# A change to a kernel

A Trainium2 kernel in Tile for eight cores. Each change is traced through the code before it is run; then its result is given, and at the end why.

## The inputs

From the reference program:

~~~python
D_MODEL = 1024
BATCH = 1
SEQ = 256
DEPTH = 1
MIX_WIDTH = D_MODEL
MOBA_HEAD_DIM = 64
MOBA_WIDTH = MIX_WIDTH // 2
MOBA_HEADS = MOBA_WIDTH // MOBA_HEAD_DIM
MOBA_BLOCK = 256
MOBA_TOPK = 3
MOBA_Q_CHUNK = 64
GDN_HEAD_DIM = 128
GDN_WIDTH = MIX_WIDTH - MOBA_WIDTH
GDN_HEADS = GDN_WIDTH // GDN_HEAD_DIM
GDN_CONV = 4
GDN_CHUNK = 64
N_GROUPS = 4
EXPERTS_PER_GROUP = 8
EXPERT_TOPK = 2
EXPERT_FF = D_MODEL // 4
RMS_EPS = 1e-6
IN_SPLITS = (MOBA_WIDTH, MOBA_WIDTH, MOBA_WIDTH, 3 * GDN_WIDTH, GDN_WIDTH, GDN_HEADS, GDN_HEADS)
IN_PROJ_WIDTH = 3 * MOBA_WIDTH + 4 * GDN_WIDTH + 2 * GDN_HEADS
kernel_name = 'hybrid_moba_gdn_hmoe'
_drawn_inputs = setup_float32
def setup_float32(seed: int = 0) -> dict:
    key = jax.random.key(0)
    ks = jax.random.split(key, 16)
    f32 = jnp.float32
    D = D_MODEL
    x = jax.random.normal(ks[0], (BATCH, SEQ, D), f32)
    attn_norm = 1.0 + 0.02 * jax.random.normal(ks[1], (DEPTH, D), f32)
    w_in = jax.random.normal(ks[2], (DEPTH, D, IN_PROJ_WIDTH), f32) * D ** -0.5
    conv_w = jax.random.normal(ks[3], (DEPTH, GDN_CONV, 3 * GDN_WIDTH), f32) * GDN_CONV ** -0.5
    A_log = jnp.log(jax.random.uniform(ks[4], (DEPTH, GDN_HEADS), f32, 1.0, 16.0))
    dt = jnp.exp(jax.random.uniform(ks[5], (DEPTH, GDN_HEADS), f32, np.log(1e-3), np.log(1e-1)))
    dt_bias = dt + jnp.log(-jnp.expm1(-dt))
    gdn_norm = 1.0 + 0.02 * jax.random.normal(ks[6], (DEPTH, GDN_HEAD_DIM), f32)
    w_out = jax.random.normal(ks[7], (DEPTH, MIX_WIDTH, D), f32) * MIX_WIDTH ** -0.5
    ffn_norm = 1.0 + 0.02 * jax.random.normal(ks[8], (DEPTH, D), f32)
    w_group = jax.random.normal(ks[9], (DEPTH, D, N_GROUPS), f32) * D ** -0.5
    w_router = jax.random.normal(ks[10], (DEPTH, D, N_GROUPS * EXPERTS_PER_GROUP), f32) * D ** -0.5
    w_gate = jax.random.normal(ks[11], (DEPTH, N_GROUPS, EXPERTS_PER_GROUP, D, EXPERT_FF), f32) * D ** -0.5
    w_up = jax.random.normal(ks[12], (DEPTH, N_GROUPS, EXPERTS_PER_GROUP, D, EXPERT_FF), f32) * D ** -0.5
    w_down = jax.random.normal(ks[13], (DEPTH, N_GROUPS, EXPERTS_PER_GROUP, EXPERT_FF, D), f32) * EXPERT_FF ** -0.5
    final_norm = 1.0 + 0.02 * jax.random.normal(ks[14], (D,), f32)
    return {'x': x, 'attn_norm': attn_norm, 'w_in': w_in, 'conv_w': conv_w, 'A_log': A_log,
            'dt_bias': dt_bias, 'gdn_norm': gdn_norm, 'w_out': w_out, 'ffn_norm': ffn_norm,
            'w_group': w_group, 'w_router': w_router, 'w_gate': w_gate, 'w_up': w_up,
            'w_down': w_down, 'final_norm': final_norm}
def setup_float32(seed=0):
    import zlib
    import numpy as np
    out = dict(_drawn_inputs(seed))
    spreads = {}
    factors = {'gdn_norm': 3.486, 'final_norm': 8.219, 'ffn_norm': 3.303}
    for name, (base, spread) in spreads.items():
        noise = np.random.default_rng([zlib.crc32(name.encode()), seed]).standard_normal(out[name].shape)
        drawn = base * np.exp(spread * noise) if base else spread * noise
        out[name] = __import__('jax').numpy.asarray(drawn.astype(out[name].dtype))
    for name, factor in factors.items():
        out[name] = (out[name] * factor).astype(out[name].dtype)
    return out
def setup_inputs():
    return {k: jnp.asarray(v).astype(jnp.bfloat16) for k, v in setup_float32(0).items()}
~~~

## The kernel

This version passes the check below. Parts that the changes do not touch are left out, as marked.

~~~python
import contextlib
import ml_dtypes
import numpy as np
import concourse.bass as bass
from concourse import mybir
F32 = mybir.dt.float32
BF = mybir.dt.bfloat16
FH = mybir.dt.float16
OP = mybir.AluOpType
AF = mybir.ActivationFunctionType
AX = mybir.AxisListType
ET = mybir.EngineType
GROUP = [list(range(8))]
NEG = -1.0e30
CAP = 32
EPS = 1e-6
OFF = 512.0
def input_shard_spec():
    return {
        "w_gate": (None, ("core_a", "core_b"), "hbm", None, None),
        "w_up": (None, ("core_a", "core_b"), "hbm", None, None),
        "w_down": (None, ("core_a", "core_b"), "hbm", None, None),
    }
def _const_tables():
    r = np.arange(128)
    p, f = r[:, None], r[None, :]
    cols = {}
    cols["m8"] = ((p // 8 == f // 8) & (p < f)).astype(np.float32)
    cols["m8T"] = cols["m8"].T
    cols["m32T"] = ((p // 32 == f // 32) & (p // 8 > f // 8)).astype(np.float32)
    cols["m128T"] = (p // 32 > f // 32).astype(np.float32)
    cols["causal"] = np.where(f > p, NEG, 0.0)
    cols["upper_s"] = (p < f) + OFF * (p == f)
    cols["iota"] = np.broadcast_to(np.arange(CAP, dtype=np.float32)[None, :], (128, CAP))
    cols["tok4"] = (p % 32 == f % 32).astype(np.float32)
    for tt in range(2):
        cols[f"sel{tt}"] = (p % 16 + 16 * tt == r[None, :32]).astype(np.float32)
    off, at, parts = {}, 0, []
    for k, v in cols.items():
        off[k] = (at, v.shape[1])
        at += v.shape[1]
        parts.append(v)
    return np.ascontiguousarray(np.concatenate(parts, 1).astype(ml_dtypes.bfloat16)), off
def kernel(tc, ins, outs):
    nc = tc.nc
    out = outs[0]
    v, s, g, t = nc.vector, nc.scalar, nc.gpsimd, nc.tensor
    carr, coff = _const_tables()
    ctab = nc.inline_tensor(carr)
    def mm(o, l, r, start=True, stop=True, tp=None):
        t.matmul(o, lhsT=l, rhs=r, start=start, stop=stop, tile_position=tp)
    with tc.sbuf_pool(name="sb", bufs=1) as sb, contextlib.ExitStack() as es:
        def T(name, shape, dt=F32):
            return sb.tile(shape, dt, name=name)
        id_ = T("id_", [128, 128], BF)
        id16 = T("id16", [128, 128], FH)
        g16 = T("g16", [128, 128], FH)
        ident = id_[:]
        x_nat = T("x_nat", [128, 2, 1024], BF)
        ct = T("ct", list(carr.shape), BF)
        vec = T("vec", [16, 128], BF)
        w_k = T("w_k", [128, 8, 128], BF)
        w_q = T("w_q", [128, 8, 128], BF)
        w_v = T("w_v", [128, 8, 128], BF)
        w_n = T("w_n", [128, 8, 128], BF)
        w_ab = T("w_ab", [128, 8, 2, 4], BF)
        w_a2 = T("w_a2", [128, 8, 2, 1], BF)
        w_m = T("w_m", [128, 8, 128], BF)
        adr = T("adr", [128, 2, 4], BF)
        gnr = T("gnr", [128, 64], BF)
        wrg = T("wrg", [128, 8, 4], BF)
        wrr = T("wrr", [128, 8, 32], BF)
        wrs = T("wrs", [128, 36], BF)
        fnp = T("fnp", [128, 8], BF)
        w_row = T("w_row", [128, 1024], BF)
        w_o = T("w_o", [128, 8, 128], BF)
        x_sl = T("x_sl", [128, 2, 128], BF)
        wgu = T("wgu", [128, 4, 8, 512], BF)
        wd = T("wd", [128, 4, 2, 1024], BF)
        fin = T("fin", [128, 256], BF)
        xv = ins["x"][0].rearrange("(t p) d -> t p d", p=128)
        w_in = ins["w_in"][0].rearrange("(k p) c -> p k c", p=128)
        wov = ins["w_out"][0].rearrange("(a r p) c -> a p r c", a=2, p=64)
        fnv = ins["final_norm"].rearrange("(q c) -> q c", q=4)
        def wload(eng, dst, off, n):
            eng.dma_start(out=dst, in_=w_in[:, :, bass.ds(off, n)])
        cvs = T("cvs", [4, 1536], BF)
        ones = T("ones", [128, 128], BF)
        ones32 = T("ones32", [128, 128])
        nhalf = T("nhalf", [128, 2])
        phalf = T("phalf", [128, 2])
        idz = T("idz", [128, 256])
        id32 = idz[:, 0:128]
        raws = {nm: T("raw_" + nm, [128, 260], FH) for nm in ("gk", "gq", "gv")}
        with tc.manual_schedule(engines={ET.SP, ET.Activation, ET.Pool, ET.DVE}):
            v.memset(ones[:], 1.0)
            v.memset(ones32[:], 1.0)
            v.memset(nhalf[:], -0.5)
            v.memset(phalf[:], 0.5)
            for nm in raws:
                v.memset(raws[nm][:, 0:4], 0.0)
            v.memset(idz[:, 128:256], 0.0)
            nc.scalar.dma_start(out=x_nat[:, 0], in_=xv[0])
            nc.scalar.dma_start(out=x_nat[:, 1], in_=xv[1])
            nc.scalar.dma_start(out=vec[0:8], in_=ins["attn_norm"][0].rearrange("(k p) -> k p", p=128))
            wload(nc.scalar, w_ab[:].rearrange("p k a b -> p k (a b)"), 3584, 8)
            nc.gpsimd.affine_select(out=id_[:], in_=ones[:], pattern=[[1, 128]], compare_op=OP.is_equal, fill=0.0, base=0, channel_multiplier=-1)
            nc.gpsimd.dma_start(out=cvs[:], in_=ins["conv_w"][0])
            nc.gpsimd.dma_start(out=adr[:, 0], in_=ins["A_log"][0:1, :].partition_broadcast(128))
            nc.gpsimd.dma_start(out=adr[:, 1], in_=ins["dt_bias"][0:1, :].partition_broadcast(128))
            g.tensor_copy(id32, ident)
            g.tensor_copy(id16[:], ident)
            g.tensor_scalar(g16[:], ident, -1.0, 0.0, OP.mult, OP.add)
            pid_v = nc.vector.partition_id()
            half = pid_v % 2
            pidj = T("pidj", [128, 1])
            v.tensor_copy(pidj[:], ones32[:, bass.ds(half * 64, 1)])
            pid_g = nc.gpsimd.partition_id()
            pid = nc.sync.partition_id()
            h128 = (pid // 2) * 128
            head = pid_g // 2
            wload(nc.sync, w_k[:], 2048 + h128, 128)
            wload(nc.sync, w_q[:], 1536 + h128, 128)
            wload(nc.sync, w_v[:], 2560 + h128, 128)
            wload(nc.sync, w_n[:, :, 64:128], 3072 + pid * 64, 64)
            wload(nc.sync, w_n[:, :, 0:64], 1024 + pid * 64, 64)
            nc.sync.dma_start(out=ct[:], in_=ctab[:, :])
            nc.sync.dma_start(out=gnr[:], in_=ins["gdn_norm"][0:1, bass.ds((pid % 2) * 64, 64)].partition_broadcast(128))
            wload(nc.sync, w_m[:, :, 0:64], pid * 64, 64)
            wload(nc.sync, w_m[:, :, 64:128], 512 + pid * 64, 64)
            nc.sync.dma_start(out=fnp[:], in_=ins["ffn_norm"][0].rearrange("(p k) -> p k", p=128))
            nc.sync.dma_start(out=wrg[:], in_=ins["w_group"][0].rearrange("(p k) c -> p k c", p=128))
            nc.sync.dma_start(out=wrr[:], in_=ins["w_router"][0].rearrange("(p k) c -> p k c", p=128))
            nc.sync.dma_start(out=wgu[:, 0, :, 0:256], in_=ins["w_gate"][0, 0, 0].rearrange("(k p) f -> p k f", p=128))
            nc.sync.dma_start(out=wrs[:, 0:4], in_=ins["w_group"][0][bass.ds(pid * 128, 128), :])
            nc.sync.dma_start(out=wrs[:, 4:36], in_=ins["w_router"][0][bass.ds(pid * 128, 128), :])
            nc.sync.dma_start(out=w_row[0:64], in_=ins["w_out"][0][bass.ds(pid * 64, 64), :])
            nc.sync.dma_start(out=w_row[64:128], in_=ins["w_out"][0][bass.ds(512 + pid * 64, 64), :])
            nc.sync.dma_start(out=wgu[:, 0, :, 256:512], in_=ins["w_up"][0, 0, 0].rearrange("(k p) f -> p k f", p=128))
            nc.sync.dma_start(out=vec[8:16], in_=ins["ffn_norm"][0].rearrange("(k p) -> k p", p=128))
            nc.sync.dma_start(out=w_o[0:64], in_=wov[0][:, :, bass.ds(pid * 128, 128)])
            nc.sync.dma_start(out=w_o[64:128], in_=wov[1][:, :, bass.ds(pid * 128, 128)])
            nc.sync.dma_start(out=wgu[:, 1, :, 0:256], in_=ins["w_gate"][0, 0, 1].rearrange("(k p) f -> p k f", p=128))
            nc.sync.dma_start(out=wgu[:, 1, :, 256:512], in_=ins["w_up"][0, 0, 1].rearrange("(k p) f -> p k f", p=128))
            nc.sync.dma_start(out=wgu[:, 2, :, 0:256], in_=ins["w_gate"][0, 0, 2].rearrange("(k p) f -> p k f", p=128))
            nc.sync.dma_start(out=wgu[:, 2, :, 256:512], in_=ins["w_up"][0, 0, 2].rearrange("(k p) f -> p k f", p=128))
            nc.sync.dma_start(out=wgu[:, 3, :, 0:256], in_=ins["w_gate"][0, 0, 3].rearrange("(k p) f -> p k f", p=128))
            nc.sync.dma_start(out=wgu[:, 3, :, 256:512], in_=ins["w_up"][0, 0, 3].rearrange("(k p) f -> p k f", p=128))
            WDP = [(m, e) for m in range(2) for e in range(4)]
            for m, e in WDP[:2]:
                nc.sync.dma_start(out=wd[:, e, m], in_=ins["w_down"][0, 0, e, m * 128 : m * 128 + 128])
        def C(name, a=0, n=None):
            o, w = coff[name]
            return ct[:, o + a : o + (n if n is not None else w)]
        def pow_(o, i, e=nhalf):
            g.tensor_tensor(o, i, e[:, 0 : i.shape[1]], OP.pow)
        psA = tc.psum_pool(name="ps", bufs=1)
        es.enter_context(tc.manual_schedule(engines={ET.PE, ET.Activation, ET.DVE, ET.Pool}))
        with psA as ps:
            def P(name, shape=None, dt=F32, tag="b"):
                return ps.tile(shape or [128, 512], dt, name=name, tag=tag, bufs=5 if tag == "b" else 1)
            def warmup(n, name):
                p = P(name, tag="kk")
                for _ in range(n):
                    mm(p[:, 0:128], ones[:], ones[:])
            warm = T("warm", [128, 1])
            s.activation(warm[:], ones32[:, 0:1], AF.Tanh)
            warmup(22, "wu0")
            cv = T("cv", [4, 3, 128], BF)
            g.tensor_copy(cv[:], cvs[:].rearrange("p (i c) -> p i c", i=3)[:, :, bass.ds(head * 128, 128)])
            ssx = T("ssx", [128, 3])
            junk = T("junk", [128, 2, 1024], BF)
            v.scalar_tensor_tensor(junk[:, 0], x_nat[:, 0], 1.0 / 1024, x_nat[:, 0], OP.mult, OP.mult, accum_out=ssx[:, 0:1])
            s.activation(junk[:, 1], x_nat[:, 1], AF.Square, scale=1.0 / 32, accum_out=ssx[:, 1:2])
            xh = T("xh", [128, 8, 256], FH)
            pvec = P("pvec", [128, 64], BF, tag="h0")
            xTp = [P(f"xTp{i}", [128, 2, 256], BF) for i in range(4)]
            anf = T("anf", [128, 8])
            vf = T("vf", [128, 12])
            KO = (2, 0, 3, 1, 6, 4, 7, 5)
            for tt in range(2):
                for i in range(8):
                    k = KO[i] if tt else i
                    t.transpose(xTp[k // 2][:, k % 2, tt * 128 : tt * 128 + 128], x_nat[:, tt, k * 128 : k * 128 + 128], ident)
                    if tt == 1 and i == 0:
                        t.transpose(pvec[:, 0:8], vec[0:8], id_[0:8, 0:8])
                        v.tensor_copy(anf[:], pvec[:, 0:8])
            for c in range(3):
                t.transpose(pvec[:, 8 + 4 * c : 12 + 4 * c], cv[:, c], id_[0:4, 0:4])
            rx = T("rx", [128, 2])
            g.tensor_scalar(ssx[:, 0:2], ssx[:, 0:2], EPS, 0.0, OP.add, OP.add)
            pow_(rx[:], ssx[:, 0:2])
            dr = T("dr", [128, 2, 128])
            g.tensor_copy(w_a2[:], w_ab[:, :, :, bass.ds(head, 1)])
            rx8 = T("rx8", [128, 2])
            adf = T("adf", [128, 2, 1])
            def mkh(k):
                if k in (2, 3, 6, 7):
                    v.tensor_scalar(xh[:, k], xTp[k // 2][:, k % 2], anf[:, k : k + 1], None, OP.mult)
                else:
                    s.activation(xh[:, k], xTp[k // 2][:, k % 2], AF.Copy, scale=anf[:, k : k + 1])
            for i in range(8):
                mkh(KO[i])
            DG = T("DG", [128, 12, 128], BF)
            v.tensor_copy(vf[:], pvec[:, 8:20])
            for tt in range(2):
                v.tensor_scalar(dr[:, tt], id32, rx[:, tt : tt + 1], None, OP.mult)
            def mkdg(e, i):
                if e is v:
                    for j in range(4 * i, 4 * i + 4):
                        v.tensor_scalar(DG[:, j], ident, vf[:, j : j + 1], None, OP.mult)
                else:
                    e.tensor_tensor(DG[:, 4 * i : 4 * i + 4], ident.unsqueeze(1).to_broadcast([128, 4, 128]), vf[:, 4 * i : 4 * i + 4].unsqueeze(2).to_broadcast([128, 4, 128]), OP.mult)
            mkdg(v, 1)
            def projT(p, w, ks_=range(8)):
                for i in ks_:
                    k = KO[i]
                    mm(p[:, 0:256], w[:, k], xh[:, k], start=i == 0, stop=i == 7)
            RB = T("RB", [128, 256])
            pab = [P(f"pab{i}", tag=f"h{i}") for i in range(2)]
            pgk = P("pgk")
            g.tensor_copy(adf[:], adr[:, :, bass.ds(head, 1)])
            pdu = P("pdu", tag="kk")
            rbp = [P("rbp", tag="kk"), P("rbp1")]
            def dum(n):
                for _ in range(n):
                    mm(pdu[:, 0:256], ident, x_nat[:, 0, 0:256])
            HS = [slice(0, 128), slice(128, 256)]
            def abp(k):
                for tt in range(2):
                    mm(pab[tt][:, 0:2], xh[:, KO[k], HS[tt]], w_a2[:, KO[k], :, 0], start=k == 0, stop=k == 7)
            dum(1)
            projT(pgk, w_k, range(6))
            abp(0)
            abp(1)
            abp(2)
            abp(3)
            mm(rbp[0][:, 0:128], ones32[:], dr[:, 0])
            projT(pgk, w_k, range(6, 8))
            mm(rbp[1][:, 0:128], ones32[:], dr[:, 1])
            for k in range(4, 8):
                abp(k)
            eA = T("eA", [128, 1])
            s.activation(eA[:], adf[:, 0], AF.Exp)
            fnt = T("fnt", [128, 16])
            fnf = fnt[:, 8:16]
            i8 = T("i8", [128, 128], BF)
            tk32 = T("tk32", [128, 128])
            mA = T("mA", [128, 2])
            g.tensor_scalar(mA[:], eA[:].to_broadcast([128, 2]), -1.0, 0.0, OP.mult, OP.add)
            mkdg(g, 0)
            nk = T("nk", [128, 2])
            fk = T("fk", [128, 2])
            def rawv(nm, p, c=slice(0, 256)):
                v.tensor_tensor(raws[nm][:, 4 + c.start : 4 + c.stop], p[:, c], RB[:, c], OP.mult)
            def conv(nm, i, p, c=slice(0, 256)):
                for j in range(4):
                    mm(p[:, 0 : c.stop - c.start], DG[:, 4 * i + j], raws[nm][:, 1 + j + c.start : 1 + j + c.stop], start=j == 0, stop=j == 3)
            aa = T("aa", [128, 2, 2])
            er = T("er", [128, 2, 2])
            tb = T("tb", [128, 2])
            gm = T("gm", [128, 2, 2])
            def mkrk(tt):
                s.activation(RB[:, HS[tt]], rbp[tt][:, 0:128], AF.Copy)
                v.tensor_tensor(raws["gk"][:, 4 + tt * 128 : 132 + tt * 128], pgk[:, HS[tt]], RB[:, HS[tt]], OP.mult)
            def mkaa(tt):
                s.activation(er[:, 0, tt : tt + 1], pab[tt][:, 0:1], AF.Abs, scale=rx[:, tt : tt + 1], bias=adf[:, 1])
            mkrk(0)
            mkrk(1)
            mkaa(0)
            mkaa(1)
            s.activation(gm[:, 0], er[:, 0], AF.Exp, scale=-1.0)
            for tt in range(2):
                v.tensor_scalar(aa[:, tt], pab[tt][:, 0:2], rx[:, tt : tt + 1], None, OP.mult)
            v.tensor_scalar(er[:, 1], aa[:, :, 0], adf[:, 1], 0.0, OP.add, OP.max)
            pgq = P("pgq")
            projT(pgq, w_q, range(3))
            pck = [P(f"pck{i}") for i in range(2)]
            thk = T("thk", [128, 256])
            ks = T("a_gk", [128, 256], FH)
            for tt in range(2):
                conv("gk", 1, pck[tt], HS[tt])
            for tt in range(2):
                s.activation(thk[:, HS[tt]], pck[tt][:, 0:128], AF.Tanh, scale=0.5)
                v.scalar_tensor_tensor(ks[:, HS[tt]], thk[:, HS[tt]], 1.0, pck[tt][:, 0:128], OP.add, OP.mult)
            projT(pgq, w_q, range(3, 8))
            kk = P("kk", tag="kk")
            kd = [kk[:, 0:128], kk[:, 128:256]]
            for tt in range(2):
                mm(kd[tt], ks[:, HS[tt]], ks[:, HS[tt]])
            pgv = P("pgv")
            s.activation(gm[:, 1], er[:, 1], AF.Exp, scale=mA[:, 0:1])
            s.activation(tb[:], aa[:, :, 1], AF.Tanh, scale=0.5)
            tq = T("tq", [128, 256])
            s.activation(tq[:], pgq[:, 0:256], AF.Copy)
            dec = T("dec", [128, 2])
            g.tensor_scalar(dec[:], gm[:, 0], 1.0, 0.0, OP.add, OP.add)
            g.tensor_tensor(dec[:], dec[:], mA[:], OP.pow)
            dd = T("dd", [128, 2, 128])
            jd = T("jd", [128, 2, 128])
            def mkjd(tt):
                v.scalar_tensor_tensor(jd[:, tt], kd[tt], 4 * EPS, id32, OP.add, OP.mult, accum_out=nk[:, tt : tt + 1])
            for tt in range(2):
                v.tensor_scalar(dd[:, tt], id32, dec[:, tt : tt + 1], gm[:, 1, tt : tt + 1], OP.mult, OP.mult)
            mkjd(0)
            mkjd(1)
            bsel = T("bsel", [128, 2])
            g.tensor_scalar(bsel[:], tb[:], 1.0, 0.5, OP.add, OP.mult)
            g.tensor_tensor(raws["gq"][:, 4:260], tq[:], RB[:], OP.mult)
            mkdg(g, 2)
            rg = P("rg")
            rg0 = P("rg0", tag="h0")
            zv = T("zv", [128, 2, 128], FH)
            st = {"mv": zv}
            projT(pgv, w_v, range(2))
            mm(rg0[:, HS[0]], ones32[:], dd[:, 0])
            mm(rg[:, HS[1]], ones32[:], dd[:, 1])
            projT(pgv, w_v, range(2, 8))
            tv = T("tv", [128, 256])
            s.activation(tv[:], pgv[:, 0:256], AF.Copy)
            g.tensor_tensor(raws["gv"][:, 4:260], tv[:], RB[:], OP.mult)
            ntp = P("ntp", [128, 256], FH)
            pcq = P("pcq")
            pnat = P("pnat")
            def pn(tt, ks_=range(8)):
                for k in ks_:
                    mm(pnat[:, HS[tt]], xh[:, k, HS[tt]], w_n[:, k, 0:128], start=k == 0, stop=k == 7)
            early = {
                "cq": lambda: conv("gq", 0, pcq),
                "Pa": lambda: pn(0, range(4)),
                "Pb": lambda: pn(0, range(4, 8)),
                "Pe": lambda: pn(1, range(4)),
                "Pf": lambda: pn(1, range(4, 8)),
                "Mz": lambda: projT(st["m"], w_m, range(4)),
                "e01": lambda: v.tensor_tensor_scan(E[:, 128:256], rg[:, 128:256], idz[:, 128:256], E[:, 127:128], OP.mult, OP.add),
                "M0": lambda: projT(st["m"], w_m, range(4, 6)),
                "M1": lambda: projT(st["m"], w_m, range(6, 8)),
            }
            SCHED = ["", "cq Pa n32", "c e01 Pb", "Pe", "", "q2 Pf n128 ff", "cv Mz", "M0", "M1 q3 sk es", "v2 wc0 m", "m2 s0", "zv0", "s1 s2 nd1", "s3", "", "vt k01 nd k0 nd0", "", "", "k1 zv1 z1", "k2 z2 s4", "k3 k4", "k5 w0", "nn", "w1 pt", "w2 w3", "pv", "wc2", "xs", "", ""]
            for n in SCHED[0].split():
                early[n]()
            st["m"] = P("pm")
            E = T("E", [128, 384])
            Nh = [T(f"Nh{i}", [128, 128], FH) for i in range(2)]
            v.reciprocal(fk[:], nk[:])
            v.tensor_tensor_scan(E[:, 0:128], rg0[:, 0:128], id32, 0.0, OP.mult, OP.add)
            v.tensor_tensor(fk[:], bsel[:], fk[:], OP.mult)
            v.tensor_tensor_scan(E[:, 256:384], rg[:, 128:256], id32, 0.0, OP.mult, OP.add)
            v.scalar_tensor_tensor(Nh[0][:], kd[0], fk[:, 0:1], E[:, 0:128], OP.mult, OP.mult)
            v.scalar_tensor_tensor(Nh[1][:], kd[1], fk[:, 1:2], E[:, 256:384], OP.mult, OP.mult)
            i16 = id16[:]
            N8, N8T, IN8T, N32T, N128T = [None] * 2, [None] * 2, [None] * 2, [None] * 2, [None] * 2
            for i in range(2):
                t.transpose(ntp[:, HS[i]], Nh[i][:], i16)
                tl = T(f"ns{i}", [128, 5, 128], FH)
                N8[i], N8T[i], IN8T[i], N32T[i], N128T[i] = (tl[:, j] for j in range(5))
                v.tensor_tensor(N8[i], Nh[i][:], C("m8"), OP.mult)
            for i in range(2):
                v.tensor_tensor(N8T[i], ntp[:, HS[i]], C("m8T"), OP.mult)
            for i in range(2):
                v.tensor_tensor(IN8T[i], i16, N8T[i], OP.subtract)
            Es = T("Es", [128, 2, 128])
            N = T("N", [128, 128], FH)
            Nn = T("Nn", [128, 128], FH)
            Nd = T("Nd", [128, 2, 128])
            Ns = [T(f"Ns{i}", [128, 128], FH) for i in range(2)]
            Nl = [T(f"Nl{i}", [128, 128], FH) for i in range(2)]
            sk = T("sk", [128, 2])
            vn = T("vn", [128, 2, 128], FH)
            PQ = T("PQ", [128, 384], FH)
            eq = T("eq", [128, 2])
            nat = T("nat", [128, 2, 128])
            zg = T("zg", [128, 2, 64])
            qT = T("qT", [64, 256], FH)
            kT = T("kT", [64, 256], FH)
            qs = T("a_gq", [128, 256], FH)
            vs = T("a_gv", [128, 256], FH)
            def f_q2():
                th = T("th_gq", [128, 256])
                s.activation(th[:], pcq[:, 0:256], AF.Tanh, scale=0.5)
                v.scalar_tensor_tensor(qs[:], th[:], 1.0, pcq[:, 0:256], OP.add, OP.mult)
            def f_q3():
                qsq = T("qsq", [128, 256], BF)
                s.activation(qsq[:], qs[:], AF.Square)
                st["qsq"] = qsq
            def f_cv():
                st["cv"] = P("pcv")
                conv("gv", 2, st["cv"])
            def f_v2():
                th = T("th_gv", [128, 256])
                s.activation(th[:], st["cv"][:, 0:256], AF.Tanh, scale=0.5)
                v.scalar_tensor_tensor(vs[:], th[:], 1.0, st["cv"][:, 0:256], OP.add, OP.mult)
            def f_zv(tt):
                return lambda: s.activation(zv[:, tt], pnat[:, HS[tt]], AF.Copy, scale=rx[:, tt : tt + 1])
            def f_es():
                g.tensor_tensor(Es[:, 0], E[:, 0:128], id32, OP.subtract)
                g.tensor_tensor(Es[:, 1], E[:, 256:384], id32, OP.subtract)
            def f_z1():
                zt = T("zt", [128, 2, 64])
                s.activation(zt[:], zv[:, :, 64:128], AF.Tanh, scale=0.5)
                gnf = T("gnf", [128, 64])
                g.tensor_scalar(gnf[:], gnr[:], 0.5, 0.0, OP.mult, OP.add)
                g.tensor_tensor(zg[:], zv[:, :, 64:128], gnf[:].unsqueeze(1).to_broadcast([128, 2, 64]), OP.mult)
                st["zt"] = zt
            def f_z2():
                v.scalar_tensor_tensor(zg[:], st["zt"][:], 1.0, zg[:], OP.add, OP.mult)
            def f_m():
                s.activation(qT[:], st["m"][0:64, 0:256], AF.Copy)
            def f_m2():
                v.tensor_tensor(kT[:], st["m"][64:128, 0:256], RB[64:128], OP.mult)
            def f_qk(b):
                def f():
                    if b == 0:
                        st["qk"] = P("qk")
                    p = st["qk"]
                    if b < 3:
                        mm(p[:, b * 128 : b * 128 + 128], ks[:, (b // 2) * 128 : (b // 2) * 128 + 128], qs[:, ((b + 1) // 2) * 128 : ((b + 1) // 2) * 128 + 128])
                    else:
                        for tt in range(2):
                            mm(p[:, 384 + tt : 385 + tt], st["qsq"][:, tt * 128 : tt * 128 + 128], ones[:, 0:1])
                return f
            def f_qk2():
                p = st["qk"]
                v.tensor_scalar(eq[:], p[:, 384:386], 128 * EPS / 4, 128 * EPS * EPS, OP.mult, OP.add)
                v.scalar_tensor_tensor(PQ[:, 0:256], p[:, 0:256], fk[:, 0:1], E[:, 0:256], OP.mult, OP.mult)
            def f_qk3():
                v.scalar_tensor_tensor(PQ[:, 256:384], st["qk"][:, 256:384], fk[:, 1:2], E[:, 256:384], OP.mult, OP.mult)
            def f_vt():
                p = P("vtp", [128, 512], FH)
                for tt in range(2):
                    t.transpose(p[:, tt * 128 : tt * 128 + 128], vs[:, tt * 128 : tt * 128 + 128], i16)
                for tt in range(2):
                    s.activation(vn[:, tt], p[:, tt * 128 : tt * 128 + 128], AF.Copy, scale=sk[:, tt : tt + 1])
            def f_sc(b):
                def f():
                    if b == 0:
                        st["sc"] = P("sc")
                    sc = st["sc"]
                    q, k = (b + 1) // 2, b // 2
                    o = sc[:, b * 128 : b * 128 + 128]
                    mm(o, qT[:, q * 128 : q * 128 + 128], kT[:, k * 128 : k * 128 + 128], stop=b == 1)
                    if b != 1:
                        mm(o, ident, C("causal"), start=False)
                return f
            def f_sc2():
                sc = st["sc"]
                mx = T("mx", [128, 2])
                v.tensor_reduce(mx[:, 0:1], sc[:, 0:128], AX.X, OP.max)
                v.tensor_reduce(mx[:, 1:2], sc[:, 128:384], AX.X, OP.max)
                nmx = T("nmx", [128, 2])
                v.scalar_tensor_tensor(nmx[:], mx[:], -0.125, rx[:], OP.mult, OP.mult)
                st["nmx"] = nmx
            def f_sc3():
                sc = st["sc"]
                nmx = st["nmx"]
                pe_ = T("pe_", [128, 384], FH)
                rs = T("rs", [128, 2])
                s.activation(pe_[:, 0:128], sc[:, 0:128], AF.Exp, bias=nmx[:, 0:1], scale=rx8[:, 0:1], accum_out=rs[:, 0:1])
                s.activation(pe_[:, 128:384], sc[:, 128:384], AF.Exp, bias=nmx[:, 1:2], scale=rx8[:, 1:2], accum_out=rs[:, 1:2])
                rr = T("rr", [128, 2])
                st["pe"], st["rr"], st["rs"] = pe_, rr, rs
            def f_pt():
                ptp = P("ptp", [128, 512], FH)
                for b in range(3):
                    t.transpose(ptp[:, b * 128 : b * 128 + 128], st["pe"][:, b * 128 : b * 128 + 128], i16)
                pT = T("pT", [128, 384], FH)
                s.activation(pT[:], ptp[:, 0:384], AF.Copy)
                st["pT"] = pT
                v.reciprocal(st["rr"][:], st["rs"][:])
            def f_pv():
                pT, mv, rr = st["pT"], st["mv"], st["rr"]
                p = P("pam")
                mm(p[:, 0:64], pT[:, 0:128], mv[:, 0, 0:64])
                mm(p[:, 64:128], pT[:, 128:256], mv[:, 0, 0:64], stop=False)
                mm(p[:, 64:128], pT[:, 256:384], mv[:, 1, 0:64], start=False)
                for tt in range(2):
                    v.tensor_scalar(nat[:, tt, 0:64], p[:, tt * 64 : tt * 64 + 64], rr[:, tt : tt + 1], None, OP.mult)
            wrw = T("wrw", [128, 8, 72], BF)
            wrh, wrl = wrw[:, :, 0:36], wrw[:, :, 36:72]
            Wc = T("Wc", [128, 36])
            xsT = T("xsT", [128, 256], BF)
            wsl = T("wsl", [128, 2, 36], BF)
            def f_wc0():
                wrf = T("wrf", [128, 8, 36])
                g.tensor_tensor(wrf[:, :, 0:4], wrg[:], fnp[:].unsqueeze(2).to_broadcast([128, 8, 4]), OP.mult)
                g.tensor_tensor(wrf[:, :, 4:36], wrr[:], fnp[:].unsqueeze(2).to_broadcast([128, 8, 32]), OP.mult)
                g.tensor_copy(wrh, wrf[:])
                g.tensor_tensor(wrl, wrf[:], wrh, OP.subtract)
                wsf = T("wsf", [128, 36])
                g.tensor_tensor(wsf[:], wrs[:], fnf[:, bass.ds(pid_g, 1)].to_broadcast([128, 36]), OP.mult)
                g.tensor_copy(wsl[:, 0], wsf[:])
                g.tensor_tensor(wsl[:, 1], wsf[:], wsl[:, 0], OP.subtract)
            wrT = T("wrT", [128, 8, 128], BF)
            def f_wc1(a):
                def f():
                    p = P(f"wrp{a}", [128, 2, 128], BF)
                    for k in range(2):
                        t.transpose(p[:, k], w_row[:].rearrange("p (d k) -> p k d", k=8)[:, 2 * a + k], ident)
                    s.activation(wrT[:, 2 * a : 2 * a + 2], p[:], AF.Copy)
                return f
            def f_xs():
                p2 = P("xsp", [128, 1024], BF)
                for tt in range(2):
                    t.transpose(p2[:, tt * 128 : tt * 128 + 128], x_sl[:, tt], ident)
                s.activation(xsT[:], p2[:, 0:256], AF.Copy)
            def f_wc2():
                p = P("wcp")
                for k in range(8):
                    mm(p[:, 0:72], wrT[:, k], wrw[:, k], start=k == 0, stop=k == 7)
                v.tensor_reduce(Wc[:], p[:, 0:72].rearrange("p (a b) -> p b a", a=2), AX.X, OP.add)
            def f_nd():
                v.scalar_tensor_tensor(N[:], kk[:, 256:384], fk[:, 0:1], E[:, 128:256], OP.mult, OP.mult)
            def f_nn():
                p = P("nnp", [128, 256], FH)
                t.transpose(p[:, 0:128], N[:], i16)
                s.activation(Nn[:], p[:, 0:128], AF.Copy)
            def f_nd2(i):
                def f():
                    v.scalar_tensor_tensor(Nd[:, i], kd[i], fk[:, i : i + 1], Es[:, i], OP.mult, OP.mult)
                    g.tensor_copy(Ns[i][:], Nd[:, i])
                    g.tensor_tensor(Nl[i][:], Nd[:, i], Ns[i][:], OP.subtract)
                return f
            def f_c():
                g.tensor_scalar(rx8[:], rx[:], 0.125, 0.0, OP.mult, OP.add)
                g.tensor_scalar(i8[:], ident, 0.125, 0.0, OP.mult, OP.add)
                g.tensor_copy(tk32[:], C("tok4"))
                g.tensor_copy(x_sl[:], x_nat[:, :, bass.ds(pid_g * 128, 128)])
            def f_sk():
                g.tensor_scalar(sk[:], nk[:], 1.0 / 16, 0.0, OP.mult, OP.add)
                pow_(sk[:], sk[:], phalf)
            def f_ff():
                p = P("pvec3", [128, 64], BF)
                t.transpose(p[:, 0:16], vec[:], id_[0:16, 0:16])
                s.activation(fnt[:], p[:, 0:16], AF.Copy)
            def f_n32():
                for i in range(2):
                    v.tensor_tensor(N32T[i], ntp[:, HS[i]], C("m32T"), OP.mult)
            def f_n128():
                for i in range(2):
                    v.tensor_tensor(N128T[i], ntp[:, HS[i]], C("m128T"), OP.mult)
            def f_k01():
                mm(kk[:, 256:384], ks[:, HS[0]], ks[:, HS[1]])
            items = {
                "cv": f_cv, "v2": f_v2, "vt": f_vt, "sk": f_sk, "q2": f_q2, "q3": f_q3, "es": f_es, "n32": f_n32, "n128": f_n128,
                "ff": f_ff, "c": f_c, "m": f_m, "m2": f_m2, "nd0": f_nd2(0), "nd1": f_nd2(1), "zv0": f_zv(0), "zv1": f_zv(1),
                "s0": f_sc(0), "s1": f_sc(1), "s2": f_sc(2), "s3": f_sc2, "s4": f_sc3, "k01": f_k01, "nd": f_nd, "nn": f_nn,
                "k0": f_qk(0), "k1": f_qk(1), "k2": f_qk(2), "k3": f_qk(3), "k4": f_qk2, "k5": f_qk3, "pt": f_pt, "z1": f_z1, "z2": f_z2,
                "w0": f_wc1(0), "w1": f_wc1(1), "w2": f_wc1(2), "w3": f_wc1(3), "xs": f_xs, "wc0": f_wc0, "wc2": f_wc2, "pv": f_pv,
            }
            for n in SCHED[1].split():
                (items[n] if n in items else early[n])()
            fill = [[items[n] if n in items else early[n] for n in line.split()] for line in SCHED[2:]]
            def filler():
                if fill:
                    for f in fill.pop(0):
                        f()
            def evac(name, p, i, neg=False):
                a = T(f"{name}_{i}", [128, 256], FH)
                if i == 0:
                    if neg:
                        v.tensor_scalar(a[:], p[:, 0:256], -1.0, None, OP.mult)
                    else:
                        v.tensor_copy(a[:], p[:, 0:256])
                else:
                    s.activation(a[:], p[:, 0:256], AF.Copy, scale=-1.0 if neg else 1.0)
                return a[:, 0:128], a[:, 128:256]
# ... lines 567 to 593 left out
            for lv, NT in (("a", N32T), ("b", N128T)):
                M, Q = [0, 0], [0, 0]
# ... lines 596 to 615 left out
            R, Z = [0, 0], [0, 0]
            def rmm(i):
                p = P(f"pr{i}", tag=f"h{i}")
                mm(p[:, 0:128], g16[:], i16, stop=False)
                mm(p[:, 0:128], i16, X[i][1], start=False, stop=False)
                mm(p[:, 0:128], Ns[i][:], X[i][1], start=False, stop=False)
                mm(p[:, 0:128], Nl[i][:], X[i][1], start=False)
                R[i] = T(f"R{i}", [128, 128], FH)
                if i == 0:
                    v.tensor_scalar(R[i][:], p[:, 0:128], -1.0, None, OP.mult)
                else:
                    s.activation(R[i][:], p[:, 0:128], AF.Copy, scale=-1.0)
            def zmm(i):
                p = P(f"pz{i}", tag=f"h{i}")
                mm(p[:, 0:128], i16, X[i][0], stop=False)
                mm(p[:, 0:128], R[i][:], X[i][0], start=False)
                Z[i] = T(f"Z{i}", [128, 128], FH)
                if i == 0:
                    v.tensor_copy(Z[i][:], p[:, 0:128])
                else:
                    s.activation(Z[i][:], p[:, 0:128], AF.Copy)
            def dummy(n, name):
                p = P(name, tag="kk")
                for _ in range(n):
                    mm(p[:, 0:256], ident, xh[:, 0])
# ... lines 641 to 654 left out
            TT = T("TT", [128, 128], FH)
# ... lines 656 to 708 left out
            PAD = 0
# ... lines 710 to 726 left out
            for m, e in WDP[2:]:
                nc.sync.dma_start(out=wd[:, e, m], in_=ins["w_down"][0, 0, e, m * 128 : m * 128 + 128])
            nc.sync.dma_start(out=fin[:], in_=bass.AP(fnv.tensor, fnv.offset, [[256, 4], [0, 32], [1, 256]]))
            i0 = cc.remote_dma_broadcast_einops(x2a[0][:], x2n[0][:], remote_sem=cc.sems[3], repeat="R p f -> S p R f")
# ... lines 731 to 737 left out
        with tc.psum_pool(name="pm", bufs=8) as pm:
            def PM(name, shape=None, dt=F32):
                return pm.tile(shape or [128, 512], dt, name=name, tag="m")
            yp = [[None] * 2, [None] * 2]
            def resid(tt):
                for hf in range(2):
                    yp[tt][hf] = PM(f"yp{tt}{hf}")
                    mm(yp[tt][hf][:].rearrange("p (r c) -> p r c", r=4), i8[:], x2a[tt][:, hf * 4 : hf * 4 + 4], stop=False)
            L = T("L", [128, 2, 36])
# ... lines 747 to 779 left out
            G = T("G", [128, 2, 4, CAP], BF)
            iob = iota[:].unsqueeze(1).to_broadcast([128, 8, CAP])
            def onehot(src):
                v.tensor_tensor(G[:].rearrange("p a e c -> p (a e) c"), iob, src.unsqueeze(2).to_broadcast([128, 8, CAP]), OP.is_equal)
# ... lines 784 to 794 left out
            def load_over(eng):
                nc.reg_load(oregs[eng], ovf[0:1, 0:1].bitcast(mybir.dt.int32))
# ... lines 797 to 806 left out
            def TS(name, *args):
                if name not in shared:
                    shared[name] = T(name, *args)
                return shared[name]
            def experts(tag, first):
# ... lines 812 to 831 left out
                for m in range(2):
                    for k in range(8):
                        for e in range(4):
                            w = wgu[:, e, k].rearrange("p (g f) -> p g f", g=2)[:, :, m * 128 : m * 128 + 128]
                            mm(ph[m][32 * e : 32 * e + 32, 0:256].rearrange("p (g f) -> p g f", g=2), xg[:, k, 32 * e : 32 * e + 32], w, start=k == 0, stop=k == 7, tp=(0, 32 * e))
                rsl = TS("rsl", [128, 1])
# ... lines 838 to 851 left out
                W = TS("W", [128, 2, 4, CAP], BF)
                WT = TS("WT", [128, 2, 128], BF)
                pt = PM("pT" + tag, [128, 1024], BF)
                for m in range(2):
                    s.activation(th[:, HS[m]], ph[m][:, 0:128], AF.Tanh, scale=rsl[:])
                def chain(m):
                    v.scalar_tensor_tensor(th[:, HS[m]], th[:, HS[m]], 1.0, ph[m][:, 0:128], OP.add, OP.mult)
                    v.tensor_tensor(hid[:, HS[m]], th[:, HS[m]], ph[m][:, 128:256], OP.mult)
                pd = []
                def down(m, hf):
                    if m == 0:
                        pd.append(PM(f"pd{tag}{hf}"))
                    for e in range(4):
                        mm(pd[hf][32 * e : 32 * e + 32, :], hT[:, m, 32 * e : 32 * e + 32], wd[:, e, m, hf * 512 : hf * 512 + 512], start=m == 0, stop=m == 1, tp=(0, 32 * e))
                chain(0)
                t.transpose(pt[:, HS[0]], hid[:, HS[0]], ident)
                s.activation(hT[:, 0], pt[:, HS[0]], AF.Copy)
                if first:
                    resid(0)
# ... lines 871 to 873 left out
                down(0, 1)
                t.transpose(pt[:, HS[1]], hid[:, HS[1]], ident)
                s.activation(hT[:, 1], pt[:, HS[1]], AF.Copy)
                if first:
                    resid(1)
# ... lines 879 to 893 left out
                for tt in range(2):
                    for hf in range(2):
                        if first:
                            mm(yp[tt][hf][:], WT[:, tt], ye[:, hf * 512 : hf * 512 + 512], start=False)
                        else:
                            px_ = PM(f"px{tag}{hf}{tt}")
                            mm(px_[:], WT[:, tt], ye[:, hf * 512 : hf * 512 + 512])
                            xs_ = TS(f"xs{tt}", [128, 512])
                            s.activation(xs_[:], px_[:], AF.Copy)
                            v.tensor_tensor(yp[tt][hf][:], yp[tt][hf][:], xs_[:], OP.add)
# ... lines 904 to 932 left out
            s.activation(jf[:], pz[:, 0:256], AF.Square, scale=1.0 / 32, accum_out=sf[:])
            pt = PM("pt")
            mm(pt[:, 0:1], tk32[:], sf[:])
            v.tensor_tensor(zf[:], pz[:, 0:256], fin[:], OP.mult)
            rf = T("rf", [128, 1])
            v.tensor_scalar(rf[:], pt[:, 0:1], EPS, None, OP.add)
            pow_(rf[:], rf[:])
            ot = T("ot", [128, 256], BF)
# ... lines 941 to 951 left out
~~~

## The check

Each version is built for the chip and then run in the instruction-level simulator with its race detector on. The run must end, and the outputs must be finite and agree with the reference within bounds. A version can fail by a data race, a semaphore race, a deadlock, NaN or inf, wrong values, a read of memory that it has not written, or a refusal by the build. The simulator fills memory that was never written with NaN and refuses most reads of bytes that still belong to an earlier tile. Tile gives a tile its slot at its first write; tiles of one tag take their slots in the order in which the code first writes them, while other ready work may be reordered; a deadlock over slots is found when the kernel is built. The race detector takes semaphore waits and drains, with what follows from them, as order. Queue order serves between TensorE's matmuls and transposes, except in the row-tile case below; on another engine it does not order a compute instruction's write after an earlier compute instruction's read, whatever the distance. It also counts as data races, when nothing orders them, two engines on one PSUM bank and 32-partition quadrant, reads included; two matmuls from different row tiles of one tiling mode into one bank and quadrant; and two Pool instructions in which different Q7 cores both read or both write the same 16 partitions, the cores being counted from each operand's start partition. A wait on an engine's compute instruction covers its earlier compute instructions. Most reads of SBUF or PSUM bytes last written under another tensor's name are refused, padding included.

## Change 1, to the kernel above

~~~diff
--- before.py
+++ after.py
@@ -132,12 +132,12 @@
             nc.sync.dma_start(out=wrg[:], in_=ins["w_group"][0].rearrange("(p k) c -> p k c", p=128))
             nc.sync.dma_start(out=wrr[:], in_=ins["w_router"][0].rearrange("(p k) c -> p k c", p=128))
             nc.sync.dma_start(out=wgu[:, 0, :, 0:256], in_=ins["w_gate"][0, 0, 0].rearrange("(k p) f -> p k f", p=128))
+            nc.sync.dma_start(out=vec[8:16], in_=ins["ffn_norm"][0].rearrange("(k p) -> k p", p=128))
             nc.sync.dma_start(out=wrs[:, 0:4], in_=ins["w_group"][0][bass.ds(pid * 128, 128), :])
             nc.sync.dma_start(out=wrs[:, 4:36], in_=ins["w_router"][0][bass.ds(pid * 128, 128), :])
+            nc.sync.dma_start(out=wgu[:, 0, :, 256:512], in_=ins["w_up"][0, 0, 0].rearrange("(k p) f -> p k f", p=128))
             nc.sync.dma_start(out=w_row[0:64], in_=ins["w_out"][0][bass.ds(pid * 64, 64), :])
             nc.sync.dma_start(out=w_row[64:128], in_=ins["w_out"][0][bass.ds(512 + pid * 64, 64), :])
-            nc.sync.dma_start(out=wgu[:, 0, :, 256:512], in_=ins["w_up"][0, 0, 0].rearrange("(k p) f -> p k f", p=128))
-            nc.sync.dma_start(out=vec[8:16], in_=ins["ffn_norm"][0].rearrange("(k p) -> k p", p=128))
             nc.sync.dma_start(out=w_o[0:64], in_=wov[0][:, :, bass.ds(pid * 128, 128)])
             nc.sync.dma_start(out=w_o[64:128], in_=wov[1][:, :, bass.ds(pid * 128, 128)])
             nc.sync.dma_start(out=wgu[:, 1, :, 0:256], in_=ins["w_gate"][0, 0, 1].rearrange("(k p) f -> p k f", p=128))
@@ -336,7 +336,7 @@
                 "M0": lambda: projT(st["m"], w_m, range(4, 6)),
                 "M1": lambda: projT(st["m"], w_m, range(6, 8)),
             }
-            SCHED = ["", "cq Pa n32", "c e01 Pb", "Pe", "", "q2 Pf n128 ff", "cv Mz", "M0", "M1 q3 sk es", "v2 wc0 m", "m2 s0", "zv0", "s1 s2 nd1", "s3", "", "vt k01 nd k0 nd0", "", "", "k1 zv1 z1", "k2 z2 s4", "k3 k4", "k5 w0", "nn", "w1 pt", "w2 w3", "pv", "wc2", "xs", "", ""]
+            SCHED = ["", "cq Pa n32", "c e01 Pb", "Pe", "", "q2 Pf n128", "cv Mz", "M0", "M1 q3 sk es", "v2 m", "m2 s0", "zv0", "s1 s2 nd1", "s3", "ff", "vt k01 nd k0 nd0", "", "wc0", "k1 zv1 z1", "k2 z2 s4", "k3 k4", "k5 w0", "nn", "w1 pt", "w2 w3", "pv", "wc2", "xs", "", ""]
             for n in SCHED[0].split():
                 early[n]()
             st["m"] = P("pm")
~~~

### Trace

1. Hunks in order.
   - Hunk 1 (SP load list): the load of `vec[8:16]` moves up to directly after the first `wgu[:, 0, :, 0:256]` load, and the `wgu[:, 0, :, 256:512]` load moves ahead of the two `w_row` loads. It touches `vec`, `wgu`, `w_row` and the SP queue. No shape or index changes.
   - Hunk 2 (`SCHED`): `ff` moves from entry 5 to entry 14, and `wc0` from entry 9 to entry 17. It touches PSUM tag "b" (`pvec3`), `fnt`/`fnf`, `wrw`, `wsl`, and the PE, Activation and Pool orders.

2. Hunk 1, overlap. `vec[8:16]` is partitions 8 to 15; `vec[0:8]` is loaded from the scalar queue. The two `wgu[:, 0]` loads cover columns 0:256 and 256:512, and `w_row[0:64]` and `w_row[64:128]` are separate. No destination is written twice, so the order of landing carries no meaning. The Trainium skill's DMA page says that DMAs on one queue are not ordered by the queue; does a reader lean on that order? Readers are `t.transpose(p[:, 0:16], vec[:], ...)`, the `w_row` transposes in `f_wc1`, and the expert matmuls. Each reads the tile by name, so Tile gives it waits on the loads themselves. `pid` is computed before the list, so the moved lines lack no register. Closed.

3. Entry count. Old entries 13 to 18 are `"s3", "", "vt ...", "", "", "k1 ..."`; new ones are `"s3", "ff", "vt ...", "", "wc0", "k1 ..."`. The length is unchanged. `SCHED[1]` runs directly and `fill` takes `SCHED[2:]`, popped one per `filler()`. The `filler()` calls are in omitted lines, but entries 25 to 27 (`pv`, `wc2`, `xs`) already had to run, and 14 and 17 come before them. Each moved item still runs once.

4. Is `fnf` written before it is read? `f_ff` ends with `s.activation(fnt[:], p[:, 0:16], AF.Copy)`; `fnf` is `fnt[:, 8:16]`. The printed reader is `g.tensor_tensor(wsf[:], wrs[:], fnf[:, bass.ds(pid_g, 1)]...)` in `f_wc0`. The writer is at 14, the reader at 17. Columns 0:16 of `pvec3` are exactly what the transpose of 16 partitions writes. An early reader of `fnf` in the omitted solver lines cannot be excluded by sight; none is printed.

5. Is `wc0` early enough? `wrw` is read by `f_wc2` at 26: `mm(p[:, 0:72], wrT[:, k], wrw[:, k], ...)`. `wc0` at 17 precedes it. `wsl` has no printed reader among the other scheduled items; its later use lies in omitted lines. Closed for `wrw`.

6. Does `ff` at 14 run tag "b" out of its five slots? First-write order from `ntp` was `ntp, pcq, pnat, pvec3, pcv, pm, sc, vtp, qk`; it becomes `ntp, pcq, pnat, pcv, pm, sc, pvec3, vtp, qk`. `pm` is first written in `Mz`, entry 6, after `pcv`.
   - Entry 6: `ntp` last serves `n128` (5), `pcq` last serves `q2` (5), and `pnat` stays for `zv1` (18). Even with all three held, `pcv` and `pm` make five. The old order had `pvec3` as one more.
   - Entry 10: `pcv` ended at `v2` (9); `pm` is read by `m` (9) and `m2` (10). `sc` starts with `pnat`, perhaps `pcv` and `pm`, pending: at most four.
   - Entry 14: `pnat` and `sc` (until `s4`, 19) are live. `pvec3` is a third.
   - Entry 15: `vtp` and then `qk` join: five even if `pvec3` is not yet drained.

7. Could omitted solver tiles also sit in tag "b" at entry 14? Those lines are not printed. `pvec3` is released by the activation in the same function and waits for nothing later than entry 14. At 15 `vtp` already needed a slot beside the same long-lived `pnat` and `sc`. No printed cycle arises; the unseen residue is small.

8. Pool queue. `wc0` now stands after the copies of `nd1` and `nd0`, and before `z1`. It waits on `fnt` (Activation, 14) and on early loads. `z1` on Pool feeds `z2` on DVE at 19, and nothing that `wc0` needs comes after it. The neighbouring Pool operands all start at partition 0, so each core keeps its own 16 partitions. `wrf`, `wsf`, `wrw` and `wsl` are separately named, so no earlier read of their bytes is overwritten.

9. PE and Activation at 14. The bf16 transpose writes 16 unit-step columns, an even count, so the pairing that the Trainium skill's PSUM page describes keeps every element in place. `pvec3` owns its bank alone, and the copy to `fnt` waits on the transpose. `x_nat`, `ks` and `kk` are untouched.

10. Weighing. No printed fault is found. The riskiest new access is the Pool read of `fnf` at 17, closed by the `fnt` activation at 14; next is the `pvec3` slot, closed by the count of at most five. Values depend only on the same operations in a new order. The forecast is a pass, with the omitted solver lines as the remaining doubt.

Verdict before the run: it passes the check (chance of passing: 93 in 100).

### Result

The version passed the check.

## Why change 1 passed

A near version read memory that it had not written, or went out of bounds:

~~~text
concourse.bass_interp.WorkerFailure: Worker process crashed during simulation: 1 (exit code 1), 2 (exit code 1), 3 (exit code 1), 4 (exit code 1), 5 (exit code 1), 6 (exit code 1), 7 (exit code 1), 8 (exit code 1)
Worker 1 raised RuntimeError: Attempt to read data for sbuf tensor fnt_316 (id: 55) accessed memory that's uninitialized
(The other workers' errors are in this exception's `raised`, and on stderr.)
~~~

From that version to this one:

~~~diff
--- before.py
+++ after.py
@@ -133,10 +133,10 @@
             nc.sync.dma_start(out=wrr[:], in_=ins["w_router"][0].rearrange("(p k) c -> p k c", p=128))
             nc.sync.dma_start(out=wgu[:, 0, :, 0:256], in_=ins["w_gate"][0, 0, 0].rearrange("(k p) f -> p k f", p=128))
+            nc.sync.dma_start(out=vec[8:16], in_=ins["ffn_norm"][0].rearrange("(k p) -> k p", p=128))
             nc.sync.dma_start(out=wrs[:, 0:4], in_=ins["w_group"][0][bass.ds(pid * 128, 128), :])
             nc.sync.dma_start(out=wrs[:, 4:36], in_=ins["w_router"][0][bass.ds(pid * 128, 128), :])
+            nc.sync.dma_start(out=wgu[:, 0, :, 256:512], in_=ins["w_up"][0, 0, 0].rearrange("(k p) f -> p k f", p=128))
             nc.sync.dma_start(out=w_row[0:64], in_=ins["w_out"][0][bass.ds(pid * 64, 64), :])
             nc.sync.dma_start(out=w_row[64:128], in_=ins["w_out"][0][bass.ds(512 + pid * 64, 64), :])
-            nc.sync.dma_start(out=wgu[:, 0, :, 256:512], in_=ins["w_up"][0, 0, 0].rearrange("(k p) f -> p k f", p=128))
-            nc.sync.dma_start(out=vec[8:16], in_=ins["ffn_norm"][0].rearrange("(k p) -> k p", p=128))
             nc.sync.dma_start(out=w_o[0:64], in_=wov[0][:, :, bass.ds(pid * 128, 128)])
             nc.sync.dma_start(out=w_o[64:128], in_=wov[1][:, :, bass.ds(pid * 128, 128)])
@@ -337,5 +337,5 @@
                 "M1": lambda: projT(st["m"], w_m, range(6, 8)),
             }
-            SCHED = ["", "cq Pa n32", "c e01 Pb", "Pe", "", "q2 Pf n128", "cv Mz", "M0", "M1 q3 sk es", "v2 m", "m2 s0", "zv0", "s1 s2 nd1", "s3", "", "vt k01 nd k0 nd0 wc0", "", "", "k1 zv1 z1", "k2 z2 s4", "k3 k4", "k5 w0", "nn ff", "w1 pt", "w2 w3", "pv", "wc2", "xs", "", ""]
+            SCHED = ["", "cq Pa n32", "c e01 Pb", "Pe", "", "q2 Pf n128", "cv Mz", "M0", "M1 q3 sk es", "v2 m", "m2 s0", "zv0", "s1 s2 nd1", "s3", "ff", "vt k01 nd k0 nd0", "", "wc0", "k1 zv1 z1", "k2 z2 s4", "k3 k4", "k5 w0", "nn", "w1 pt", "w2 w3", "pv", "wc2", "xs", "", ""]
             for n in SCHED[0].split():
                 early[n]()
~~~

The easiest place to break is the order of `ff` and `wc0` in `SCHED`. `f_wc0` runs `g.tensor_tensor(wsf[:], wrs[:], fnf[:, bass.ds(pid_g, 1)].to_broadcast([128, 36]), OP.mult)`, and `fnf` is `fnt[:, 8:16]`. The only printed writer of `fnt` is `s.activation(fnt[:], p[:, 0:16], AF.Copy)` in `f_ff`.

Here `ff` is in entry 14 and `wc0` in entry 17. `fill.pop(0)` takes entries in list order, so the write is traced first and Tile makes the Pool read wait for it. The passing kernel before the change had the same protection with entries 5 and 9.

The near version had `wc0` in entry 15 and `ff` in entry 22. Its read was traced before any write existed, so there was no producer to wait on. The message names it: a read of sbuf tensor `fnt_316` met memory that is uninitialized. The load lines do not explain that, since `vec` feeds `fnt` only through `f_ff`.

The deciding rule comes from the code and the message: a read waits for its producer only if that write is already traced. The other end also holds: `wc0` at 17 precedes `wc2` at 26, which reads `wrw`.

The trace in hindsight. The forecast was right. Step 4 decided it, by setting the `fnt` writer at entry 14 against the `fnf` reader at 17; step 5 closed the other end, 17 before `wc2` at 26. The slot count in step 6 recounts to five at entry 15: `pnat`, `sc`, `pvec3`, `vtp`, `qk`. Steps 3, 4, 5 and 7 left doubts on left-out lines (the `filler()` calls, an early reader of `fnf`, a reader of `wsl`, solver tiles in tag "b"); the pass settles these for the simulator. A chip was not run.

To carry over. When items of a hand-written issue list are moved, check for each moved item that every tile it reads has its writer earlier in the list, and that its own outputs still precede their readers; Tile orders a read only after a write already traced.
